# A change to a kernel

A Trainium2 kernel in raw Bass. Each change is traced through the code before it is run; then its result is given, and at the end why.

## The inputs

From the reference program:

~~~python
D_MODEL = 1024
BATCH = 1
SEQ = 256
DEPTH = 1
GRID_W = 64
CTX_LEN = 256
HEAD_DIM = 64
ROPE_THETA = 10000.0
NORM_EPS = 1e-6
F32 = jnp.float32
A_HEADS = 4
A_QK = HEAD_DIM
A_V = 2 * HEAD_DIM
A_QBLOCK = 128
B_HEADS = 4
B_DK = HEAD_DIM // 2
B_DV = HEAD_DIM
B_GATE_RANK = 16
B_GATE_TAU = 16.0
B_CHUNK = 64
C_HEADS = 4
C_DH = HEAD_DIM
NA_ROWS = 8
NA_COLS = 16
A_WIDTH = A_HEADS * A_V
B_WIDTH = B_HEADS * B_DV
C_WIDTH = C_HEADS * C_DH
MIX_WIDTH = A_WIDTH + B_WIDTH + C_WIDTH
IN_SIZES = (A_HEADS * 2 * A_QK, A_HEADS * 2 * A_QK, A_WIDTH,
            B_HEADS * B_DK, B_HEADS * B_DK, B_WIDTH, B_WIDTH, 2 * B_GATE_RANK,
            C_WIDTH, C_WIDTH, C_WIDTH)
IN_WIDTH = sum(IN_SIZES)
N_GROUPS = 4
EXPERTS_PER_GROUP = 8
N_EXPERTS = N_GROUPS * EXPERTS_PER_GROUP
TOP_K = 2
EXPERT_HIDDEN = 512
MOE_BLOCK = 128
DEPTH_2 = 2
CHUNK = 64
Q_BLOCK = 128
EPS = 1e-6
A_HEADS_2 = 8
A_NOPE = 64
A_ROPE = 32
A_VDIM = 64
A_QLORA = 256
A_KVLORA = 128
B_DIM = 64
POOL_CH = 64
def setup_inputs(seed=0):
    out = dict(first_inputs(seed))
    for name, value in second_inputs(seed + 1).items():
        if name != "x":
            out[name + "_2"] = value
    return out
def setup_inputs(seed=0):
    import zlib
    import numpy as np
    out = dict(_drawn_inputs(seed))
    spreads = {}
    factors = {'diff_sub_g': 3.909,
     'gla_b_decay': 3.305,
     'gla_norm_g': 5.83,
     'na_rel_bias': 50.343,
     'b_router_group': 7.248,
     'b_router_expert': 3.128,
     'q_norm_g_2': 3.09,
     'kv_norm_g_2': 3.105,
     'b_group_2': 8.0,
     'b_expert_2': 2.843,
     'final_g_2': 21.352,
     'pool_scale_2': 3.116}
    for name, (base, spread) in spreads.items():
        noise = np.random.default_rng([zlib.crc32(name.encode()), seed]).standard_normal(out[name].shape)
        drawn = base * np.exp(spread * noise) if base else spread * noise
        out[name] = jnp.asarray(drawn.astype(out[name].dtype))
    for name, factor in factors.items():
        out[name] = (out[name] * factor).astype(out[name].dtype)
    return out
~~~

## The kernel

This version passes the check below. Parts that the changes do not touch are left out, as marked.

~~~python
from contextlib import ExitStack
import numpy as np
import concourse.bass as bass
from concourse import mybir
F32 = mybir.dt.float32
I32 = mybir.dt.int32
ALU = mybir.AluOpType
ACT = mybir.ActivationFunctionType
AX = mybir.AxisListType.X
P = 128
D = 1024
KD = D // P
S = 256
NT = S // P
SLOT = 2048
HOME = 12
RING = 18
MORE = 3
ROUND = 6
UP = 4
TURN = RING // ROUND
NE = 32
NG = 4
EG = NE // NG
GRID = 64
GROUP = 4
W = 32
BIG = 1e30
EPS = 1e-6
LAM_INIT = 0.2
CONST_COLS = {"ident": P, "ones": P, "tri": P, "ones64": P, "slot64": P, "slot32": P, "slot128": P, "iota8": 80,
              "step1": 8, "step2": 8}
CONST1_COLS = {"rope_cos": 2 * 64, "rope_sin": 2 * 64, "nb_mask": GRID, "mask_fwd": 32, "mask_bwd": 32}
CONST2_COLS = {"rope_cos": 2 * 32, "rope_sin": 2 * 32, "chunk_mask": P, "strict_mask": P, "pool": 4 * 2 * S}
def offsets(cols):
    at, out = 0, {}
    for name, n in cols.items():
        out[name] = (at, n)
        at += n
    return out, at
def rope_table(n_tokens, dim, positions):
    inv = np.float32(10000.0) ** (-np.arange(16, dtype=np.float32) / np.float32(16))
    cos, sin = [], []
    for pos in positions:
        ang = pos.astype(np.float32)[:, None] * inv.astype(np.float32)
        cos += [np.cos(ang), np.cos(ang)]
        sin += [-np.sin(ang), np.sin(ang)]
    cos, sin = (np.concatenate(x, axis=1).astype(np.float32) for x in (cos, sin))
    tile = lambda t: t.reshape(n_tokens // P, P, dim).transpose(1, 0, 2).reshape(P, -1)
    return tile(cos), tile(sin)
def shape_constants():
    r = np.arange(P)
    t = np.arange(S)
    c = {
        "ident": np.eye(P),
        "ones": np.ones((P, P)),
        "tri": r[:, None] < r[None, :],
        "ones64": (r[:, None] // 64) == (r[None, :] // 64),
        "slot64": np.broadcast_to(r % 64, (P, P)),
        "slot32": np.broadcast_to(r % 32, (P, P)),
        "iota8": np.broadcast_to(np.arange(80) % 8, (P, 80)),
        "slot128": np.broadcast_to(r, (P, P)),
        "step1": np.broadcast_to(2 * np.arange(8) + 1, (P, 8)),
        "step2": np.broadcast_to(np.arange(8) + 1, (P, 8)),
    }
    cos, sin = rope_table(S, 64, [t // GRID, t % GRID])
    q = r % GRID
    start = np.clip(q - 8, 0, GRID - 16)
    k = np.arange(GRID)
    inside = (k[None, :] >= start[:, None]) & (k[None, :] < start[:, None] + 16)
    s32, t32 = r[:, None] % 32, np.arange(32)[None, :]
    c1 = {
        "rope_cos": cos, "rope_sin": sin, "nb_mask": np.where(inside, 0.0, -BIG),
        "mask_fwd": t32 >= s32, "mask_bwd": s32 >= t32,
    }
    cos, sin = rope_table(S, 32, [t])
    pool = np.zeros((4, S, S))
    for g, w in enumerate((2, 4, 8, 16)):
        for tt in range(S):
            lo = max(0, tt - w + 1)
            pool[g, lo:tt + 1, tt] = np.float32(1.0) / np.float32(min(tt + 1, w))
            pool[g, tt, tt] -= 1.0
    pool = pool.reshape(4, 2, P, S).transpose(2, 0, 1, 3).reshape(P, -1)
    c2 = {
        "rope_cos": cos, "rope_sin": sin,
        "chunk_mask": np.where(r[None, :] // 64 <= r[:, None] // 64, 0.0, -BIG),
        "strict_mask": np.where(r[None, :] < r[:, None], 0.0, -BIG),
        "pool": pool,
    }
    pack = lambda d, cols: np.concatenate([np.asarray(d[n], np.float32).reshape(P, -1) for n in cols], axis=1)
    return {"const0": pack(c, CONST_COLS), "const1": pack(c1, CONST1_COLS), "const2": pack(c2, CONST2_COLS)}
# ... lines 92 to 118 left out
sumsq mean sqrt_done xn x_T xT_v xT_s unit_mm unit_v unit_s rot_tile zero_done
# ... lines 120 to 126 left out
const2 params2 written scale lam lam_sums lam_exp router_w zero_tile ranked w_cur """.split()
# ... lines 128 to 137 left out
        self.sems, self.n = sems, {name: 0 for name in sems}
# ... lines 139 to 147 left out
        self.sems = plan.sems
# ... lines 149 to 165 left out
        self.sems, self.n, self.pos = sems, {"piece_used": 0, "up_used": 0, "down_used": 0}, 0
# ... lines 167 to 200 left out
def hybrid_kernel(nc, ins, out):
    first_pieces, second_pieces = straight_pieces()
    row_places, n_rows = offsets(ROWS)
    c0, n_c0 = offsets(CONST_COLS)
    c1, n_c1 = offsets(CONST1_COLS)
    c2, n_c2 = offsets(CONST2_COLS)
    with ExitStack() as ctx:
        def sb(name, cols, dt=F32, rows=P):
            return ctx.enter_context(nc.sbuf_tensor(name, [rows, cols], dt))[:, :]
        sems = {name: ctx.enter_context(nc.semaphore(name)) for name in SEMS}
# ... lines 211 to 220 left out
        C0 = {n: const0[:, a:a + w] for n, (a, w) in c0.items()}
        ident, ones, tri = C0["ident"], C0["ones"], C0["tri"]
        small = sb("small", 400)
        modT = small[:, 0:96].rearrange("p (j i) -> p j i", i=2)
        scaleT = small[:, 96:120].rearrange("p (n k) -> p n k", k=KD)
# ... lines 226 to 231 left out
        gain_pk = cols[:, 64:80].rearrange("p (l k) -> p l k", k=KD)
        norm2_pk, scale_pk, shift_pk = cols[:, 40:48], cols[:, 48:56], cols[:, 56:64].unsqueeze(2)
        psum = ctx.enter_context(nc.psum_tensor("psum", [P, 8, 512], F32))
        ps = [psum[:, b, :] for b in range(8)]
# ... lines 236 to 240 left out
        hTf = area(KD * 2 * S)
# ... lines 242 to 258 left out
        more = [arena[:, 16896 + SLOT * n:16896 + SLOT * n + SLOT] for n in range(MORE)]
        hT = hTf.rearrange("p (k n) -> p k n", k=KD)
        h2T = cxf.rearrange("p (k n) -> p k n", k=KD)
# ... lines 262 to 270 left out
        mixT = mixf.rearrange("p (k n) -> p k n", k=KD)
# ... lines 272 to 296 left out
        silu_sb, hid, hidT = work[:, 800:928], work[:, 928:1056], work[:, 1056:1184]
        y_sb = work[:, 1440:1952]
        gate_y = work[:, 1696:1952]
        raw = work[:, 1952:2464]
        got = work[:, 2464:2976]
        junk, junk2, cq_tmp = work[:, 2048:3072], psum[:, 4:6, :].rearrange("p b n -> p (b n)"), mixf[:, 0:256]
        router_w = arena[:, 15360:15648].rearrange("p (k n) -> p k n", k=KD)
        rt = arena[:, 15648:16896]
        ranks = rt[:, 1104:1104 + 4 * (NE + GROUP)].rearrange("p (r e) -> p r e", e=NE + GROUP)
        chosen = rt[:, 128:192].rearrange("p (t e) -> p t e", t=NT)
        lg = rt[:, 192:272].rearrange("p (t n) -> p t n", t=NT)
        lg5 = lg.rearrange("p t (r e) -> p t r e", e=EG)
        first5 = rt[:, 0:80].rearrange("p (t r e) -> p t r e", t=NT, e=EG)
        top5, mark5 = (rt[:, a:a + 10].rearrange("p (t r) -> p t r", t=NT) for a in (80, 90))
        top4, mark4 = (rt[:, a:a + 8].rearrange("p (t r) -> p t r", t=NT) for a in (100, 108))
        second4, rest4 = (rt[:, a:a + 64].rearrange("p (t g e) -> p t g e", t=NT, e=EG) for a in (272, 336))
        r4 = rt[:, 480:480 + 8 * 6].rearrange("p (n t g) -> p n t g", t=NT, g=NG)
        r1 = rt[:, 544:544 + 2 * 16].rearrange("p (n t) -> p n t", t=NT)
        extra_f = rt[0:1, 664:696]
# ... lines 316 to 321 stand in the diff
        gates_dram = [bias_dram[GRID * 28 * P + D * i:GRID * 28 * P + D * i + D] for i in range(4)]
        res_tmp = arena[:, 18432:19456]
        def lie(start, n):
            return arena[:, start:start + n]
        const2 = lie(4096, n_c2)
        C2 = {n: const2[:, a:a + w] for n, (a, w) in c2.items()}
        low = 4096 + n_c2
        cq = lie(low, 832).rearrange("p (t n) -> p t n", t=NT)
        pool_u = lie(low + 832, 512).rearrange("p (t n) -> p t n", t=NT)
        bqT = lie(low + 1344, 512).rearrange("p (h n) -> p h n", h=2)
        bkT = lie(low + 1856, 512).rearrange("p (h n) -> p h n", h=2)
        bv = lie(low + 2368, 512).rearrange("p (t n) -> p t n", t=NT)
        pool_dT = lie(low + 2880, 512).rearrange("p (c n) -> p c n", c=2)
        pool_w = lie(low + 3392, 128).rearrange("p (c n) -> p c n", c=2)
        st_z = lie(low + 3520, 1536).rearrange("p (m n) -> p m n", m=2)
        rot2a = lie(low + 5056, 256).rearrange("p (h n) -> p h n", h=8)
        rot2b = lie(low + 5312, 256).rearrange("p (h n) -> p h n", h=8)
        key_rot = lie(low + 5568, 64).rearrange("p (t n) -> p t n", t=NT)
        st_e = lie(14336, 1536).rearrange("p (m n) -> p m n", m=2)
# ... lines 341 to 366 left out
        def w_cols(slot, width):
            return piece_at(slot, KD * width).rearrange("p (k n) -> p k n", k=KD)
# ... lines 369 to 457 left out
        def attention_pe(pe, at, kinds, between=None, fill=None):
            items = items_of(kinds)
            def scores(i):
# ... lines 461 to 463 left out
                for m in range(2):
                    if kind == "mla":
                        q, k = q2T[0:96, 2 * g + m, P * t:P * t + P], k2T[0:96, 2 * g + m, 0:P * (t + 1)]
                    else:
                        k_all = knT if kind == "na" else kaT
                        r = slice(64 * m, 64 * m + 64)
# ... lines 470 to 472 left out
            def turns(i):
# ... lines 474 to 478 left out
                for m in range(1 if kind == "diff" else 2):
                    bank = turned_of(kind, i, m)
                    for c in range(keys_of(kind, t) // P):
                        mm = pe.transpose(bank[:, P * c:P * c + P], pr_of(kind)[:, i % 2, m, P * c:P * c + P], ident)
# ... lines 483 to 521 left out
        def attention_act(act, at, kinds, between=None):
# ... lines 523 to 535 left out
            def copies(i):
# ... lines 537 to 542 left out
                for m in range(1 if kind == "diff" else 2):
                    bank = turned_of(kind, i, m)
                    ins_ = act.activation(prT_of(kind)[:, group % 2, m, 0:c, P * t:P * t + P],
                                          bank[:, 0:P * c].rearrange("p (c n) -> p c n", c=c), ACT.Copy)
# ... lines 547 to 558 left out
        def attention_dve(dve, at, link, kinds, between=None):
            items = items_of(kinds)
            scale = {"na": 1.0, "diff": 0.125, "mla": 96.0 ** -0.5}
            def maxima(i):
# ... lines 563 to 568 left out
                if kind == "mla":
                    z = score_of(kind, i)[:, :, n - P:n]
                    link(dve.tensor_tensor(z, z,
                                           C2["chunk_mask"].unsqueeze(1).broadcast_to([P, 2, P]), ALU.add))
# ... lines 573 to 626 left out
        def residual_dve(dve, at, link, bank, done, gate=None, quarters=False, first=None):
            if done == "out_mm":
                at(done, 3)
            for t in range(NT):
# ... lines 631 to 637 left out
                if done == "out_mm" and t == NT - 1:
                    for n in range(2):
                        if n:
                            dve.wait_ge(*at(done))
                        half, src = slice(512 * n, 512 * n + 512), ps[bank + 2 * t + n]
# ... lines 643 to 655 left out
        def root_ahead_act(act):
            act.activation(cols[:, 88:89], ones[:, 0:1], ACT.Sqrt)
# ... lines 658 to 706 left out
        def norm_dve(dve, at, link, scale, shift, by_partition=False):
            rstd_dve(dve, at, link)
            for t in range(NT):
                dst, src = xn[:, t, :], X[:, t, :]
                if by_partition:
                    dst = dst.rearrange("q (k p) -> q k p", k=KD)
                    src = src.rearrange("q (p k) -> q k p", k=KD)
                dve.tensor_scalar(dst, src, rstd[:, t:t + 1], None, ALU.mult).then_inc(sems["xn"], 1)
            turned_dve(dve, at, scale, shift)
        def turned_dve(dve, at, scale, shift):
            for b in range(2):
                dve.wait_ge(*at.plus("x_T", b + 1))
                for k in (2 * b, 2 * b + 1):
                    src = ps[4 + b][:, S * (k % 2):S * (k % 2) + S]
                    if shift is None:
                        ins_ = dve.tensor_scalar(h2T[:, k, :], src, scale[:, k:k + 1], None, ALU.mult)
                    else:
                        ins_ = dve.tensor_scalar(h2T[:, k, :], src, scale[:, k:k + 1], shift[:, k, 0:1], ALU.mult, ALU.add)
                ins_.then_inc(sems["xT_v"], 1)
            at("x_T", 4)
# ... lines 727 to 729 left out
        def turned_act(act, at, scale, shift):
            for b in range(2, 4):
                act.wait_ge(*at.plus("x_T", b + 1))
                for k in (2 * b, 2 * b + 1):
                    src = ps[4 + b][:, S * (k % 2):S * (k % 2) + S]
                    ins_ = act.activation(h2T[:, k, :], src, ACT.Identity, scale=scale[:, k:k + 1],
                                          bias=0.0 if shift is None else shift[:, k, 0:1])
                ins_.then_inc(sems["xT_s"], 1)
            at("x_T", 4)
        def clear_pe(pe, at, adds):
            pe.wait_ge(*at("zero_tile"))
            at("resid", adds - NT)
            for t in range(NT):
                pe.wait_ge(*at("resid"))
                for b in range(2 * t, 2 * t + 2):
                    pe.matmul(ps[b], zeros, X[:, t, 0:512], start=True, stop=True)
        def idle_pe(pe, n, bank=6):
            for _ in range(n):
                pe.matmul(ps[bank], ident, const0[:, 0:512], start=True, stop=True)
        def idle_sum_pe(pe, n):
            for _ in range(n):
                pe.matmul(ps[0], zeros, const0[:, 0:512], start=False, stop=True, skip_group_check=True)
        def norm_pe(pe, at, idle):
            for t in range(NT):
                pe.wait_ge(*at("xn"))
                for b in range(4):
                    for k in (2 * b, 2 * b + 1):
                        o = S * (k % 2) + P * t
                        mm = pe.transpose(ps[4 + b][:, o:o + P], xn[:, t, P * k:P * k + P], ident)
                    if t == NT - 1:
                        mm.then_inc(sems["x_T"], 1)
            idle(1)
            pe.wait_ge(*at("xT_v", 2))
            pe.wait_ge(*at("xT_s", 2))
        def final_dve(dve, at, link):
            rstd_dve(dve, at, link)
# ... lines 766 to 775 stand in the diff
            r = ps[5][:, 0:3 * NE].rearrange("p (n e) -> p n e", e=NE)
            pe.matmul(r[:, 0, :], tri, chosen[:, 0, :], start=True, stop=True)
            pe.matmul(r[:, 1, :], tri, chosen[:, 1, :], start=True, stop=False)
            pe.matmul(r[:, 1, :], ones, chosen[:, 0, :], start=False, stop=True)
            for t in range(NT):
                mm = pe.matmul(r[:, 2, :], ones, chosen[:, t, :], start=(t == 0), stop=(t == 1))
# ... lines 782 to 787 stand in the diff
            act.activation(r1[:, 6, :], r1[:, 6, :], ACT.Exp).then_inc(sems["lg_exp"], 1)
        def route_dve(dve, at, link, which):
            def first_of(x, rows_, top, mark, where):
                wide = [P, NT, rows_, EG]
                flat = where.rearrange("p t r e -> p (t r e)")
                link(dve.tensor_reduce(top, x, AX, ALU.max))
                link(dve.tensor_tensor(where, x, top.unsqueeze(3).broadcast_to(wide), ALU.is_equal))
                link(dve.scalar_tensor_tensor(flat, flat, -16.0, C0["iota8"][:, 0:NT * rows_ * EG], ALU.mult, ALU.add))
                link(dve.tensor_reduce(mark, where, AX, ALU.min))
# ... lines 797 to 804 stand in the diff
            first_of(lg5, 1 + NG, top5, mark5, first5)
            link(dve.scalar_tensor_tensor(rest4, first5[:, :, 1:, :], -BIG, lg5[:, :, 1:, :], ALU.mult, ALU.add))
            first_of(rest4, NG, top4, mark4, second4)
            link(dve.tensor_tensor(rest4, first5[:, :, 1:, :], second4, ALU.add))
            dve.tensor_tensor(chosen.rearrange("p t (g e) -> p t g e", g=NG), rest4, group_marks(), ALU.mult)\
                .then_inc(sems["route"], 1)
            dve.tensor_tensor(r4[:, 1, :, :], lg[:, :, 0:NG], top5[:, :, 0:1].broadcast_to([P, NT, NG]), ALU.subtract)\
                .then_inc(sems["lg"], 1)
            dve.tensor_tensor(r4[:, 2, :, :], top5[:, :, 1:], first5[:, :, 0, 0:NG], ALU.mult)
            link(dve.tensor_tensor(r4[:, 3, :, :], top4, first5[:, :, 0, 0:NG], ALU.mult))
            link(dve.tensor_reduce(r1[:, 3:6:2, :], r4[:, 2:4, :, :], AX, ALU.add))
            dve.tensor_tensor(r1[:, 6, :], r1[:, 5, :], r1[:, 3, :], ALU.subtract).then_inc(sems["lg"], 1)
            dve.wait_ge(*at("route"))
            dve.wait_ge(*at("rank_mm"))
            r = ps[5][:, 0:3 * NE].rearrange("p (n e) -> p n e", e=NE)
            link(dve.scalar_tensor_tensor(chosen, r[:, 0:NT, :], 1.0, chosen, ALU.add, ALU.mult))
            if which == 1:
                link(dve.tensor_scalar(ranks[:, 0:NT, 0:NE], chosen, -1.0, None, ALU.add))
            else:
                for t in range(NT):
                    ins_ = dve.tensor_scalar(woven(ranks[:, t, 0:NE]), chosen[:, t, :].rearrange("p (g b e) -> p g b e", g=NG, b=NG),
                                             -1.0, None, ALU.add)
                link(ins_)
        def woven(x):
            return x.rearrange("p (b g e) -> p g b e", b=NG, g=NG)
        def group_marks():
            return first5[:, :, 0, 0:NG].unsqueeze(3).broadcast_to([P, NT, NG, EG])
        def route_gates_dve(dve, at, link, which):
            wide = lambda x: x.unsqueeze(2).unsqueeze(3).broadcast_to([P, NT, NG, EG])
# ... lines 834 to 843 left out
            if which == 1:
                link(dve.tensor_tensor(ranks[:, NT:, 0:NE].rearrange("p t (g e) -> p t g e", g=NG), rest4, group_marks(),
                                       ALU.mult))
            else:
                for t in range(NT):
                    ins_ = dve.tensor_tensor(woven(ranks[:, NT + t, 0:NE]), rest4[:, t].rearrange("p g (b e) -> p g b e", e=2),
                                             first5[:, t, 0, 0:NG].unsqueeze(2).unsqueeze(3).broadcast_to([P, NG, NG, 2]), ALU.mult)
                link(ins_)
        def extra_rounds_dve(dve, at, link, which):
            r = ps[5][:, 0:3 * NE].rearrange("p (n e) -> p n e", e=NE)
            at_once = experts_of(which)
            link(dve.tensor_scalar(extra_f, r[0:1, 2, :], 1.0 / W, None, ALU.mult))
            link(dve.tensor_tensor(extra_cmp, extra_f.unsqueeze(2).broadcast_to([1, NE, 8]),
                                   C0["step2"][0:1, :].unsqueeze(1).broadcast_to([1, NE, 8]), ALU.is_gt))
            link(dve.tensor_reduce(extra_f, extra_cmp, AX, ALU.add))
            if which == 1:
                dve.tensor_copy(extra[:, NE:NE + 1], extra_f[:, 0:1])
                link(dve.tensor_copy(extra[:, 0:NE], extra_f))
            else:
                link(dve.tensor_reduce(extra_m.rearrange("p (b g) -> p g b", b=NG),
                                       extra_f.rearrange("p (g b e) -> p g b e", g=NG, b=NG), AX, ALU.max))
                link(dve.tensor_copy(extra[:, 0:NE // at_once], extra_m[:, 0:NE // at_once]))
# ... lines 866 to 868 left out
        def next_extra(eng, name, own):
            place = slice(own, own + 1) if isinstance(own, int) else bass.ds(own, 1)
# ... lines 871 to 874 left out
        def each_round(eng, name, at, which, per_turn, round_, last_round=None, done=None, apart=0, counted=False):
            n_rounds = NE // experts_of(which)
# ... lines 877 to 899 left out
        def quadrant(j):
            return slice(W * j, W * j + W)
        U, Y, G, GT = ps[4], ps[5], ps[6], ps[7]
        def experts_pe(pe, at, plan, which, part):
# ... lines 904 to 910 left out
            stage = plan.stage(NE // at_once)
# ... lines 912 to 928 left out
            def turn_gathered():
                for b in range(blocks):
                    mm = pe.transpose(GT[:, P * b:P * b + P], raw[:, P * b:P * b + P], ident)
# ... lines 932 to 935 left out
            def turn_gates():
                for t in range(NT):
                    mm = pe.transpose(U[:, S + P * t:S + P * t + P], sel_gate[:, t, :], ident)
                mm.then_inc(sems["w_ct"], 1)
            def combine(half_done=None):
                for t in range(NT):
                    for n in range(n_col):
                        r = slice(w * n, w * n + w)
# ... lines 944 to 949 left out
            def up(turn, i):
                out_ = lambda j: U[quadrant(j), 0:2 * P].rearrange("p (u n) -> p u n", u=2)
                if which == 1:
                    for piece in range(4):
                        wt = slot_ready(turn, i, piece).rearrange("p (k u q n) -> p k u q n", k=2, u=2, q=4)
                        for kk in range(2):
                            k = 2 * piece + kk
                            for j in range(4):
                                mm = pe.matmul(out_(j), chosen_rows(k, 0), wt[:, kk, :, j, :],
                                               start=(k == 0), stop=(k == KD - 1))
                else:
                    for piece in range(4):
                        slot_ready(turn, i, piece)
                    for k in range(KD):
                        for j in range(4):
                            e, half = j // 2, j % 2
                            wt = pair_of(i, e)[:, :, S * k + P * half:S * k + P * half + P]
                            mm = pe.matmul(out_(j), chosen_rows(k, e), wt, start=(k == 0), stop=(k == KD - 1))
# ... lines 968 to 985 left out
            def round_(turn, i, own, last):
# ... lines 987 to 1004 left out
                pe.transpose(U[:, 0:P], hid, ident).then_inc(sems["w_ht"], 1)
# ... lines 1006 to 1021 left out
        def experts_act(act, at, which, part):
# ... lines 1023 to 1025 left out
            def gathered(count):
                act.wait_ge(sems["w_g"], count)
                act.activation(raw[:, 0:wide], G[:, 0:wide], ACT.Copy).then_inc(sems["w_raw"], 1)
            def round_(turn, i, own, last):
# ... lines 1030 to 1035 left out
                act.activation(hidT, U[:, 0:P], ACT.Copy).then_inc(sems["w_hsb"], 1)
                if which == 2:
                    act.wait_ge(sems["w_y"], v)
                    act.activation(y_sb[:, 0:wide], Y[:, 0:wide], ACT.Copy).then_inc(sems["w_ysb"], 1)
# ... lines 1040 to 1046 left out
        def experts_dve(dve, at, link, which, part, scale, shift):
# ... lines 1048 to 1052 left out
            ids = C0["slot32"][:, 0:W]
            it = now[:, 0:4 * at_once].rearrange("p (r e) -> p r e", e=at_once)
            split = lambda x: x[:, 0:P * blocks].rearrange("p (b j s) -> p b j s", b=blocks, s=w)
            by_chunk = lambda x: x.rearrange("p (j b) -> p b j", b=blocks).unsqueeze(3).broadcast_to([P, blocks, n_col, w])
# ... lines 1057 to 1060 left out
            def marks():
                for t in range(NT):
                    ins_ = dve.tensor_tensor(sel[:, t, 0:w].rearrange("p (e s) -> p e s", e=at_once),
                                             ids.unsqueeze(1).broadcast_to([P, at_once, W]),
                                             it[:, t, :].unsqueeze(2).broadcast_to([P, at_once, W]), ALU.is_equal)
                ins_.then_inc(sems["w_sel"], 1)
            def gates(count):
                dve.wait_ge(sems["w_sel"], count)
                for t in range(NT):
                    full = [P, n_col, at_once, W]
                    ins_ = dve.tensor_tensor(sel_gate[:, t, :].rearrange("p (n e s) -> p n e s", n=n_col, e=at_once),
                                             sel[:, t, 0:w].rearrange("p (e s) -> p e s", e=at_once).unsqueeze(1)
                                             .broadcast_to(full),
                                             it[:, NT + t, :].unsqueeze(1).unsqueeze(3).broadcast_to(full), ALU.mult)
# ... lines 1075 to 1144 left out
                           ap=[base.ap[0], (2 * S, 4), (S + P, 2), (1, 32)])
        def second_block_loads(sp, plan, straight):
            for layer in range(2):
                straight(second_pieces, layer)
                pairs = [NG * g + b for b in range(NG) for g in range(NG)]
                expert_loads(sp, plan, second_sources(layer), (sems["q_sb"], NT * (1 + layer)), 2 + layer, NT * (3 + 2 * layer),
                             pairs)
        def second_block_pool(pool, at):
            for layer in range(2):
                pool.wait_ge(sems["moe_mm"], 1 + layer)
                if layer == 0:
                    pool.wait_ge(*at("fin_x", NT))
                pool.dma_start(const2, ins["const2"]).then_inc(sems["const2"], 16)
                for m in range(2):
                    pool.dma_start(pool_w[64 * m:64 * m + 64, :, :], ins["pool_w_2"][layer]
                                   .rearrange("(c m) k n -> m k c n", m=2)[m]).then_inc(sems["pool_w"], 16)
                pool.wait_ge(*at("mixed"))
                for name, dst in (("w_group_2", router_w[:, :, 0:NG]), ("w_expert_2", router_w[:, :, NG:])):
                    pool.dma_start(dst, ins[name][layer].rearrange("(p k) n -> p k n", p=P)).then_inc(sems["router_w"], 16)
                for name, dst in (("b_group_2", router_b[:, 0:NG]), ("b_expert_2", router_b[:, NG:])):
                    pool.dma_start(dst, ins[name][layer:layer + 1, :].to_broadcast([P, dst.shape[1]]))\
                        .then_inc(sems["router_w"], 16)
                pool.memset(zeros, 0.0).then_inc(sems["zero_tile"], 1)
            pool.wait_ge(sems["up_used"], UP * (NE + NE // 2 + 1))
            pool.dma_start(final_g, ins["final_g_2"].rearrange("(o n) -> o n", o=1).to_broadcast([P, D]))\
                .then_inc(sems["final_gain"], 16)
        def second_block_pe(pe, at, plan, piece_ready):
            for layer in range(2):
                idle_pe(pe, 2 - layer)
                for n in (2 - layer, 2):
                    pe.wait_ge(*at("resid"))
                    idle_pe(pe, n)
                for _ in range(NT if layer == 0 else 0):
                    pe.wait_ge(*at("xg"))
                    idle_pe(pe, 1)
                norm_pe(pe, at, lambda n: idle_pe(pe, n, bank=0))
                slot = piece_ready(("win2", 0))
                w = w_cols(slot, WIN2_WIDTH[0])
                for part in range(2):
                    for c in range(2):
                        for k in range(KD):
                            col = 256 * part + P * c
                            mm = pe.matmul(ps[4 + part][:, S * c:S * c + S], w[:, k, col:col + P], h2T[:, k, :],
                                           start=(k == 0), stop=(k == KD - 1))
                    mm.then_inc(sems["p2_mm"], 1)
# ... lines 1190 to 1193 left out
                def tokens_mm(part):
                    for t in range(NT):
                        for k in range(KD):
                            mm = pe.matmul(ps[6 + part][:, S * t:S * t + S], h2T[:, k, P * t:P * t + P],
                                           w[:, k, S * part:S * part + S], start=(k == 0), stop=(k == KD - 1))
# ... lines 1199 to 1202 left out
                for t in range(NT):
                    for m in range(2):
                        for hp in range(2):
                            n = P * (t + 1)
                            r = slice(64 * m, 64 * m + 64)
# ... lines 1208 to 1223 left out
                for t in range(NT):
                    for k in range(KD):
                        mm = pe.matmul(ps[4 + t][:, 0:416], h2T[:, k, P * t:P * t + P], w[:, k, 0:416],
                                       start=(k == 0), stop=(k == KD - 1))
# ... lines 1228 to 1231 left out
                for b, (t, c) in enumerate(((0, 0), (1, 0), (1, 1))):
                    for h in range(4):
                        mm = pe.transpose(ps[b][:, P * h:P * h + P], st_block(st_e, h, t)[:, P * c:P * c + P], ident)
# ... lines 1235 to 1238 left out
                for g in range(4):
                    r = slice(64 * (g % 2), 64 * (g % 2) + 64)
# ... lines 1241 to 1254 left out
                for t in range(NT):
                    for c in range(3):
                        mm = pe.transpose(ps[4 + t][:, P * c:P * c + P], cq[:, t, P * c:P * c + P], ident)
# ... lines 1258 to 1276 left out
                for t in range(NT):
                    pe.wait_ge(*at("q_sb"))
                    pe.wait_ge(*at("kv_sb"))
                    for b in range(4):
                        src = q_tok if b < 2 else k_tok
                        for h in range(4):
                            mm = pe.transpose(ps[4 * t + b][0:96, P * h:P * h + P], src[:, t, 4 * (b % 2) + h, :], ident)
# ... lines 1284 to 1297 left out
        def second_block_act(act, at, link):
            for layer in range(2):
                (turned_act if layer == 0 else norm_act)(act, at, PT["norm1_g_2"][:, KD * layer:KD * layer + KD], None)
                act.wait_ge(*at("p2_mm"))
                act.activation(bqT.rearrange("p h n -> p (h n)"), ps[4], ACT.Copy, scale=0.125).then_inc(sems["p2_s"], 1)
# ... lines 1303 to 1309 left out
                act.activation(pool_dT.rearrange("p c n -> p (c n)"), ps[6], ACT.Copy).then_inc(sems["pool_ds"], 1)
                at("p2_mm", 3)
                for t in range(NT):
                    act.wait_ge(*at("p2_mm"))
                    act.activation(cq[:, t, :], ps[4 + t][:, 0:416], ACT.Copy).then_inc(sems["p2_s"], 1)
# ... lines 1315 to 1319 left out
                for b, (t, c) in enumerate(((0, 0), (1, 0), (1, 1))):
                    ins_ = act.activation(st_pT[:, :, c, P * t:P * t + P], ps[b].rearrange("p (h n) -> p h n", h=4), ACT.Copy)
# ... lines 1322 to 1324 left out
                for t in range(NT):
                    act.wait_ge(*at("kv_mm"))
                    kv = psum[:, 4 * t + 2:4 * t + 4, :].rearrange("p b n -> p (b n)").rearrange("p (h u n) -> p h u n", h=8, u=2)
                    act.activation(k_tok[:, t, :, 0:64], kv[:, :, 0, :], ACT.Copy)
                    act.activation(v2[:, t, :, :], kv[:, :, 1, :], ACT.Copy).then_inc(sems["kv_sb"], 1)
                for t in range(NT):
                    for b in range(2):
                        act.wait_ge(*at.plus("head_T", 4 * t + b + 1))
                        act.activation(q2T[0:96, 4 * b:4 * b + 4, P * t:P * t + P],
                                       ps[4 * t + b][0:96, :].rearrange("p (h n) -> p h n", h=4), ACT.Copy)\
# ... lines 1335 to 1340 left out
        def second_block_dve(dve, at, link):
            for layer in range(2):
                if layer == 0:
                    turned_dve(dve, at, PT["norm1_g_2"][:, 0:KD], None)
                    gain_dve(dve)
                else:
                    norm_dve(dve, at, link, PT["norm1_g_2"][:, KD:2 * KD], None)
# ... lines 1348 to 1353 left out
                mask = C2["strict_mask"].unsqueeze(1).broadcast_to([P, 2, P])
# ... lines 1355 to 1365 left out
                for t in range(NT):
                    for h in range(4):
                        n = P * (t + 1)
                        ins_ = dve.tensor_tensor_scan(st_block(st_s, h, t)[:, ::-1], ones[:, 0:1].broadcast_to([P, n]),
# ... lines 1370 to 1406 left out
                for t in range(NT):
                    dve.wait_ge(*at("q_mm"))
                    q = psum[:, 4 * t:4 * t + 2, :].rearrange("p b n -> p (b n)")[:, 0:768].rearrange("p (h n) -> p h n", h=8)
                    cos = C2["rope_cos"][:, 32 * t:32 * t + 32].unsqueeze(1).broadcast_to([P, 8, 32])
                    sin = C2["rope_sin"][:, 32 * t:32 * t + 32]
                    dve.tensor_copy(q_tok[:, t, :, 0:64], q[:, :, 0:64])
                    for b in range(2):
                        dve.tensor_tensor(rot2b[:, :, 16 * b:16 * b + 16], q[:, :, 80 - 16 * b:96 - 16 * b],
                                          sin[:, 16 * b:16 * b + 16].unsqueeze(1).broadcast_to([P, 8, 16]), ALU.mult)
                    dve.tensor_copy(k_tok[:, t, :, 64:96], key_rot[:, t, :].unsqueeze(1).broadcast_to([P, 8, 32]))
# ... lines 1417 to 1430 left out
                dve.wait_ge(*at("router_w", 64))
# ... lines 1432 to 1457 left out
        def _(pool):
# ... lines 1459 to 1471 left out
            pool.dma_start(router_b[:, 0:NG], ins["b_router_group"].to_broadcast([P, NG])).then_inc(sems["params2"], 16)
            pool.dma_start(router_b[:, NG:NG + NE], ins["b_router_expert"].to_broadcast([P, NE])).then_inc(sems["params2"], 16)
# ... lines 1474 to 1485 left out
            for dram, part in zip(gates_dram, (2, 5, 4, 3)):
                pool.dma_start(dram.rearrange("(k p) -> p k", p=P), modT[:, KD * part:KD * part + KD, 0],
# ... lines 1488 to 1491 left out
                    off = (7 * h + 3 - r) * P + 63
                    pitch = 28 * P - 1
                    src = bias_dram[off:off + GRID * pitch].rearrange("(q n) -> q n", n=pitch)[:, 0:4 * P]\
                        .rearrange("q (k c) -> q k c", k=4)[:, :, 0:GRID]
                    pool.dma_start(nb_bias[64 * (r % 2):64 * (r % 2) + 64, r // 2, h, :]
                                   .rearrange("q (k c) -> q k c", k=4), src).then_inc(sems["loaded_bias"], 16)
            pool.wait_ge(sems["loaded_bias"], 64 + 16 * 16)
            for t in range(NT):
                b4 = nb_bias[:, t, :, :].rearrange("p h (k c) -> p (h k) c", c=GRID)
                pool.tensor_tensor(b4, b4, C1["nb_mask"].unsqueeze(1).broadcast_to([P, 16, GRID]), ALU.add)\
                    .then_inc(sems["bias_masked"], 1)
            pool.wait_ge(sems["gate_row"], 64)
            for dram, dst in zip(gates_dram[2:], (scale_pk, shift_pk[:, :, 0])):
                pool.dma_start(dst, dram.rearrange("(p k) -> p k", p=P)).then_inc(sems["rows_pk"], 16)
            pool.wait_ge(sems["pv_sb"], 2)
            pool.dma_start(gate_sb, gates_dram[0].rearrange("(o n) -> o n", o=1).to_broadcast([P, D]))\
                .then_inc(sems["gate_mix_in"], 16)
            pool.wait_ge(*at("mixed"))
            pool.dma_start(router_w[:, :, 0:NG], ins["w_router_group"][0].rearrange("(p k) n -> p k n", p=P))\
                .then_inc(sems["router_w"], 16)
            pool.dma_start(router_w[:, :, NG:], ins["w_router_expert"][0].rearrange("(p k) n -> p k n", p=P))\
                .then_inc(sems["router_w"], 16)
            pool.memset(zeros, 0.0).then_inc(sems["zero_tile"], 1)
            pool.wait_ge(*at("logits"))
            for n in range(4):
                pool.dma_start(gate_y[W * n:W * n + W, :], gates_dram[1][S * n:S * n + S].rearrange("(o n) -> o n", o=1)
                               .to_broadcast([W, S])).then_inc(sems["gate_moe_in"], 16)
            pool.wait_ge(sems["up_used"], UP)
            pool.dma_start(final_g, ins["final_g"].rearrange("(o n) -> o n", o=1).to_broadcast([P, D]))                .then_inc(sems["final_gain"], 16)
            second_block_pool(pool, at)
        @block.tensor
        def _(pe):
            at = Tally(sems)
            plan = Ring(sems)
            for name in ("pe", "pe_more"):
                windows[name] = counter(pe, f"window_{name}")
            def piece_ready(piece):
                slot, sem, value, _ = plan.place(dmas_of(piece))
                pe.wait_ge(sem, value)
                return slot
            def turn(dst, src):
                return pe.transpose(dst, src, ident[0:src.shape[0], 0:src.shape[0]])
            pe.wait_ge(sems["params"], PARAMS)
            turn(ps[4][:, 0:n_rows], rows[0:n_rows, :]).then_inc(sems["c_T"], 1)
# ... lines 1536 to 1559 left out
            def tokens_turn(chunks):
                for k in chunks:
                    if k >= 4:
                        pe.wait_ge(sems["xT_v" if k % 2 == 0 else "xT_s"], (k - 4) // 2 + 1)
# ... lines 1564 to 1566 left out
                    mm.then_inc(sems["x_T"], 1)
# ... lines 1568 to 1571 left out
            tokens_turn(range(4, KD))
            pe.wait_ge(*at("xT_v", 4))
            pe.wait_ge(*at("xT_s", 4))
# ... lines 1575 to 1578 left out
            for n, (kind, of, what, i, who) in enumerate(UNITS):
                if kind != "X" and of != piece:
                    if 2 <= of <= 5:
                        modulate(next(mods))
                    if of == 5:
# ... lines 1584 to 1586 left out
                        for d in range(2):
                            for g in range(4):
                                r = slice(32 * g, 32 * g + 32)
# ... lines 1590 to 1597 left out
                if what == "gb":
                    for k in range(KD):
                        for g in range(4):
                            mm = pe.matmul(bank[32 * g:32 * g + 32, 0:P], w[:, k, 0:32], hT[:, k, P * g:P * g + P],
                                           start=(k == 0), stop=(k == KD - 1))
                elif kind == "T":
                    col, m, tokens = where[what]
                    for k in range(KD):
                        mm = pe.matmul(bank[0:m, 0:tokens], w[:, k, col + P * i:col + P * i + m], hT[:, k, 0:tokens],
                                       start=(k == 0), stop=(k == KD - 1))
                elif kind == "K":
                    for k in range(KD):
                        mm = pe.matmul(bank, hT[:, k, P * i:P * i + P], w[:, k, :], start=(k == 0), stop=(k == KD - 1))
# ... lines 1611 to 1631 left out
            for d in range(2):
                pe.wait_ge(*at("gla_qk"))
                blocks_mm(square(slice(0, P), d, P - P * d, P), d, "l0", "l0", P * d, P - P * d, P)
                for u in range(2):
                    o = P * u
                    key, query = 64 * d, 64 - 64 * d
                    blocks_mm(square(slice(key, key + 64), u, o + query, 64), d, "l1", "l1", o + key, o + query, 64)
                    for v in range(2):
                        key, query = 64 * v + 32 * d, 64 * v + 32 - 32 * d
                        blocks_mm(square(slice(key, key + 32), u, o + query, 32), d, "l2", "l2", o + key, o + query, 32)
                    for j in range(4):
                        a = 32 * j
                        rows_ = slice(a, a + 32)
# ... lines 1645 to 1656 left out
            def between_na(i):
                if i == -1:
                    gla_values_pe(pe, at)
                if i == 0:
                    pe.wait_ge(*at("o_sq"))
                    for t in range(NT):
                        for b in range(2):
                            o = S + 4 * t + 2 * b
                            mm = pe.matmul(ps[6][:, o:o + 2], gl_s[:, b, P * t:P * t + P], C0["ones64"][:, 0:P:64],
                                           start=True, stop=True)
                    mm.then_inc(sems["gla_ss"], 1)
                if i == 3:
                    pe.wait_ge(*at("gla_sqrt"))
                    pe.wait_ge(*at.plus("pv_sb", 1))
                    for t in range(NT):
                        for h in range(4):
                            rows_ = slice(64 * (h % 2), 64 * (h % 2) + 64)
                            mm = pe.matmul(ps[6 + h // 2][rows_, S + P * t:S + P * t + P],
                                           gl_r[:, 4 * t + h:4 * t + h + 1].broadcast_to([P, 64]), ident,
# ... lines 1676 to 1680 left out
            for b in range(2):
                mm = pe.matmul(ps[6 + b], ones, oS[:, 2 * b:2 * b + 2, :].rearrange("p h n -> p (h n)"), start=True, stop=True)
# ... lines 1683 to 1694 left out
        def _(act):
# ... lines 1696 to 1709 left out
            act.dma_start(gain_pk, ins["norm2_g_2"].rearrange("l (p k) -> p l k", k=KD)).then_inc(sems["params"], 16)
            act.dma_start(norm2_pk, ins["norm2_g"].rearrange("l (p k) -> p (l k)", k=KD)).then_inc(sems["params"], 16)
# ... lines 1712 to 1725 left out
            def mod_copy(j):
# ... lines 1727 to 1729 left out
                act.activation(mod_row[:, j % 2, :], ps[j % 2][:, 0:P], ACT.Copy).then_inc(sems["mod_row"], 1)
# ... lines 1731 to 1733 left out
            for k in range(1, KD, 2):
                act.wait_ge(sems["x_T"], k + 1)
                link(act.activation(hT[:, k, 0:S], ps[4 + k % 4][:, 0:S], ACT.Identity,
                                    bias=modT[:, k, 0:1], scale=scaleT[:, 0, k:k + 1]))
                act.activation(hT[:, k, S:2 * S], ps[4 + k % 4][:, S:2 * S], ACT.Identity,
                               bias=modT[:, k, 1:2], scale=scaleT[:, 1, k:k + 1]).then_inc(sems["xT_s"], 1)
            at("x_T", KD)
# ... lines 1741 to 1759 left out
            for n, (kind, of, what, i, who) in enumerate(UNITS):
# ... lines 1761 to 1775 left out
                if kind == "X":
                    dst = qaT if what == "qa" else kaT
                    ins_ = act.activation(dst[:, :, P * i:P * i + P], bank.rearrange("p (c n) -> p c n", c=4), ACT.Copy)
                elif what == "qb":
                    ins_ = act.activation(qbT, bank[:, 0:S], ACT.Copy, scale=32.0 ** -0.5)
                elif what == "gb":
                    ins_ = act.activation(glow[:, 0:P], bank[:, 0:P], ACT.Copy)
                elif what == "rb":
                    ins_ = act.activation(rT[:, i, :], bank[:, 0:S], ACT.Silu)
                elif what == "qn":
                    ins_ = act.activation(qnT[:, i, :], bank[:, 0:S], ACT.Copy, scale=0.125)
                elif what == "kn":
                    ins_ = act.activation(knT[:, i, :], bank, ACT.Copy)
                else:
                    ins_ = act.activation(va[:, i, :], bank, ACT.Copy)
# ... lines 1791 to 1794 left out
            for h in range(4):
                act.activation(ctT[h].rearrange("p s n -> p (s n)"), ps[4 + h], ACT.Copy).then_inc(sems["c_sb"], 1)
# ... lines 1797 to 1813 left out
        def _(dve):
# ... lines 1815 to 1831 left out
            def mod_columns(j):
                dve.wait_ge(*at("mod_t"))
                dve.tensor_tensor(modT[:, 4 * j:4 * j + 4, :],
                                  ps[2 + j % 2][:, 0:P].rearrange("p (g i) -> p g i", i=32)[:, :, 0:2],
                                  PT["b_mod"][:, 4 * j:4 * j + 4].unsqueeze(2).broadcast_to([P, 4, 2]), ALU.add)\
# ... lines 1837 to 1840 left out
            for i in range(2):
                link(dve.tensor_scalar(scaleT[:, i, :], modT[:, KD:2 * KD, i], 1.0, None, ALU.add))
                link(dve.tensor_tensor(scaleT[:, i, :], scaleT[:, i, :], PT["norm1_g"], ALU.mult))
            dve.sem_inc(sems["scale"], 1)
            for k in range(0, KD, 2):
                dve.wait_ge(sems["x_T"], k + 1)
                link(dve.tensor_scalar(hT[:, k, 0:S], ps[4 + k % 4][:, 0:S], scaleT[:, 0, k:k + 1], modT[:, k, 0:1],
                                       ALU.mult, ALU.add))
                dve.tensor_scalar(hT[:, k, S:2 * S], ps[4 + k % 4][:, S:2 * S], scaleT[:, 1, k:k + 1],
                                  modT[:, k, 1:2], ALU.mult, ALU.add).then_inc(sems["xT_v"], 1)
            at("x_T", KD)
# ... lines 1852 to 1857 left out
            def rotate(bank, tile):
                cos = C1["rope_cos"][:, 64 * tile:64 * tile + 64].unsqueeze(1).broadcast_to([P, 8, 64])
# ... lines 1860 to 1862 left out
                for b in range(2):
                    dve.tensor_tensor(b4[:, :, :, b, :], x4[:, :, :, 1 - b, :],
                                      s4[:, :, b, :].unsqueeze(1).broadcast_to([P, 8, 2, 16]), ALU.mult)
                return cos
            def gates():
# ... lines 1868 to 1875 left out
                for d in range(2):
                    for s in range(2):
                        ins_ = dve.tensor_tensor_scan(pre[:, d, s, :], ones[:, 0:1].broadcast_to([P, S]),
# ... lines 1879 to 1883 left out
            def decayed(d):
# ... lines 1885 to 1887 left out
                for lv in range(4):
# ... lines 1889 to 1891 left out
                    link(dve.tensor_tensor(dif[:, lv, :].rearrange("p (b n) -> p b n", n=blk), v,
                                           v[:, :, mid:mid + 1].broadcast_to([P, S // blk, blk]), ALU.subtract))
# ... lines 1894 to 1974 left out
            link(dve.tensor_tensor(b4.rearrange("p h u n -> p (h u) n"), b4.rearrange("p h u n -> p (h u) n"),
                                   C1["mask_bwd"].unsqueeze(1).broadcast_to([P, 8, 32]), ALU.mult))
            dve.wait_ge(*at("at_sb"))
            for j in range(4):
                rows_ = slice(32 * j, 32 * j + 32)
                dg = diagonals(rows_, 32 * j)
                ins_ = dve.tensor_tensor(dg, dg, C1["mask_fwd"][rows_, :].unsqueeze(1).unsqueeze(1)
                                         .broadcast_to([32, 4, 2, 32]), ALU.mult)
            link(ins_)
            for j in range(4):
                rows_ = slice(32 * j, 32 * j + 32)
# ... lines 1986 to 2025 left out
            at("router_w", 32)
# ... lines 2027 to 2034 left out
def kernel(**inputs):
    import concourse.bacc as bacc
    from concourse.bass_utils import run_bass_kernel_spmd
    arrays = {n: np.ascontiguousarray(inputs[n]) for n in INS}
# ... lines 2039 to 2046 left out
~~~

## The check

Each version is built for the chip and then run in the instruction-level simulator with its race detector on. The run must end, and the outputs must be finite and agree with the reference within bounds. A version can fail by a data race, a semaphore race, a deadlock, NaN or inf, wrong values, a read of memory that it has not written, or a refusal by the build. The simulator fills memory that was never written with NaN and refuses most reads of bytes that still belong to an earlier tile.

## Change 1, to the kernel above

~~~diff
--- before.py
+++ after.py
@@ -316,6 +316,7 @@
         extra_cmp = rt[0:1, 704:960].rearrange("p (e j) -> p e j", j=8)
         extra = ctx.enter_context(nc.sbuf_tensor("extra", [1, NE + 1], I32))
         zeros = rt[:, 960:1088]
+        lgT = rt[:, 704:960]
         extra_m = rt[0:1, 1088:1104]
         final_g = arena[:, 19456:20480]
         gate_sb = vbf[:, D:2 * D]
@@ -766,10 +767,18 @@
             gain_dve(dve)
         def route_pe(pe, at, which):
             pe.wait_ge(*at("router_w", 32 if which == 1 else 64))
+            halves = [ps[4][0:NG + NE, 0:S], ps[6][64:64 + NG + NE, 0:S]]
+            for k in range(KD):
+                mm = pe.matmul(halves[k % 2], router_w[:, k, :], h2T[:, k, :], start=(k < 2), stop=(k >= KD - 2))
+                if k >= KD - 2:
+                    mm.then_inc(sems["x_T"], 1)
+            pe.wait_ge(*at("xT_s"))
+            pe.wait_ge(*at("xT_v"))
             for t in range(NT):
-                for k in range(KD):
-                    mm = pe.matmul(ps[4][:, 64 * t:64 * t + NG + NE], h2T[:, k, P * t:P * t + P], router_w[:, k, :],
-                                   start=(k == 0), stop=(k == KD - 1))
+                for m in range(2):
+                    r = slice(64 * m, 64 * m + NG + NE)
+                    mm = pe.matmul(ps[7][:, 64 * t:64 * t + NG + NE], lgT[r, P * t:P * t + P], ident[r, r],
+                                   start=(m == 0), stop=(m == 1))
             mm.then_inc(sems["logits"], 1)
             idle_sum_pe(pe, 3)
             pe.wait_ge(*at("route"))
@@ -782,6 +791,9 @@
             mm.then_inc(sems["rank_mm"], 1)
             idle_sum_pe(pe, 1)
         def route_act(act, at):
+            act.wait_ge(*at("x_T"))
+            act.activation(lgT[0:NG + NE, :], ps[4][0:NG + NE, 0:S], ACT.Copy).then_inc(sems["xT_s"], 1)
+            at("x_T")
             act.wait_ge(*at("lg"))
             act.activation(r4[:, 1, :, :], r4[:, 1, :, :], ACT.Exp).then_inc(sems["lg_exp"], 1)
             act.wait_ge(*at("lg"))
@@ -797,8 +809,10 @@
                 link(dve.tensor_tensor(where, where, mark.unsqueeze(3).broadcast_to(wide), ALU.is_equal))
             dve.memset(ranks[:, :, NE:], -1.0)
             link(dve.memset(lg[:, :, NG:EG], -BIG))
+            dve.wait_ge(*at("x_T", 2))
+            dve.tensor_copy(lgT[64:64 + NG + NE, :], ps[6][64:64 + NG + NE, 0:S]).then_inc(sems["xT_v"], 1)
             dve.wait_ge(*at("logits"))
-            src = ps[4][:, 0:128].rearrange("p (t n) -> p t n", t=NT)
+            src = ps[7][:, 0:128].rearrange("p (t n) -> p t n", t=NT)
             bias = router_b.unsqueeze(1).broadcast_to([P, NT, NG + NE])
             dve.tensor_tensor(lg[:, :, 0:NG], src[:, :, 0:NG], bias[:, :, 0:NG], ALU.add)
             link(dve.tensor_tensor(lg[:, :, EG:EG + NE], src[:, :, NG:NG + NE], bias[:, :, NG:], ALU.add))
~~~

### Trace

1. The diff, in order.
 - Hunk 1: `lgT = rt[:, 704:960]`, 256 fp32 columns, the same bytes as `extra_cmp` on partition 0.
 - Hunk 2, `route_pe`: eight matmuls into `ps[4][0:36]` and `ps[6][64:100]`; two increments of `x_T`; waits on `xT_s` and `xT_v`; four matmuls from `lgT` into `ps[7]`.
 - Hunk 3, `route_act`: waits on `x_T`, copies `ps[4]` to `lgT[0:36]`, increments `xT_s`, and advances its tally once more.
 - Hunk 4, `route_dve`: waits on `x_T` for 2, copies `ps[6]` to `lgT[64:100]`, increments `xT_v`, and reads the logits from `ps[7]`.

2. Shapes of the first product. `router_w[:, k, :]` is [128, 36], stationary. `h2T[:, k, :]` is [128, 256], moving. The output is [36, 256]. Trips k=0 and k=1 start the two groups; k=2 (middle) accumulates into `ps[4]`; k=6 and k=7 stop them. Each group receives four k values. The second output starts at partition 64, a legal column tile, and 36 columns fit from there. 256 fp32 values are 1024 bytes, inside one bank. The groups lie in different banks, so neither start clears the other's bits.

3. Are banks 4, 6 and 7 free? `norm_pe` transposes into `ps[4]` to `ps[7]`, then waits for 2 of `xT_v` and 2 of `xT_s`. Those counts cover the reads of banks 4 and 5 by Vector and of banks 6 and 7 by Scalar. The new writes follow these waits. The residual sums in banks 0 to 3 are not touched.

4. Do the counts agree? Let the value of `x_T` after the norm be b. Trip k=6 gives b+1 and k=7 gives b+2. `turned_act` ends with `at("x_T", 4)`, so Scalar waits for b+1 and then tallies to b+2. Vector tallies `at("x_T", 2)`, hence b+2. Both increments come from matmuls, which the Trainium skill page on TensorE says complete in program order, so b+1 means that the `ps[4]` group is complete. PE waits for one more of each of `xT_s` and `xT_v`, matching the two copies. Later norm waits begin from the raised tallies. The visible absolute waits on these semaphores belong to the opening of the kernel. The full call sequence is left out; nothing printed disagrees.

5. Can the exchange deadlock? PE issues both `x_T` increments before it waits. Scalar reaches its copy before waiting on `lg`; Vector reaches its copy before waiting on `logits`. Neither copy needs the result of the second product. The printed order closes this suspicion.

6. Who writes `lgT` before PE reads it? Rows 0:36 come from Scalar over all 256 columns; rows 64:100 come from Vector over all 256 columns. The matmul slices are exactly those rows, with columns 0:128 and 128:256. Rows 36:64 and 100:128 are never read. The copies have one PSUM input and an SBUF output, both fp32. Partition starts of 0 and 64 are suitable.

7. Does `lgT` collide with `extra_cmp`? Vector writes `extra_cmp` after waiting on `logits`, which the last reader of `lgT` increments. At the next routing, PE work downstream of Vector precedes the `x_T` increment that Scalar waits on. `lg` is at 192:272, `r1` at 544:576, `extra_f` at 664:696 and `zeros` starts at 960, all outside. `st_e` ends at arena column 15872, while `lgT` starts at 16352. The reuse is separated in place or order by the printed lines.

8. Values of the second product. For t=0, m=0, `lgT[0:36, 0:128]` is stationary and `ident[0:36, 0:36]` moving, giving [128, 36]. For m=1, `ident[64:100, 64:100]` is also a 36-square identity. With start on m=0 and accumulation on m=1, the result is the sum over even and odd k. For t=1 the columns are 64:100, and its start clears bits only, so the finished t=0 data stay. The consumer reads columns 0:128 of bank 7 as two groups of 64, using the first 36 of each. The arithmetic is right apart from fp32 rounding order. The unwritten gap columns are not selected.

9. Are the writes into bank 7 ordered in the array? The lines are `r = slice(64 * m, 64 * m + NG + NE)` and `pe.matmul(ps[7][:, 64 * t:...], lgT[r, ...], ident[r, r], ...)`. Operand starts pick the row position: m=0 begins at row 0 and m=1 at row 64. With 36 rows each, they occupy separate row groups. Both outputs cover partitions 0 to 127 of bank 7. The Trainium skill page on PSUM says that different row tiles may not access one bank at the same time, that software must synchronise them, and that such writes into one bank and quadrant raise a collision. The TensorE page says that matmuls on distinct row groups run concurrently, starting about 4 ns apart.

10. Does anything separate them? The waits on `xT_s` and `xT_v` stand before the loop over t. Between m=0 and m=1 there is neither a wait nor an increment; the only increment follows t=1, m=1. In-order completion is not exclusion from overlap. The sequence row 0, row 64, row 0, row 64 gives three adjacent changes of row tile in the same bank. Here the second also accumulates onto the first's very addresses, all four quadrants included. This suspicion stays open.

11. Do the new column tiles share that fault? `halves` uses full 128-row contraction and banks 4 and 6, so no separate row tiles meet there. Scalar reads bank 4 after its last matmul while PE may write only bank 6. Vector reads bank 6 after k=7, and PE writes bank 7 only after both copies. Later use of bank 7 as `GT` follows Vector's routing work. Those cross-engine bank accesses are separated.

12. Weighing. Counts, coverage, arithmetic and buffer reuse hold. The remaining fault is the pair of row tiles writing one region of bank 7 with nothing between them, a PSUM bank conflict by the stated hardware rule. Its appearance depends on whether the race check follows row tiles within the TensorE queue; if it does not, the result should be correct. The forecast leans narrowly to a bank conflict.

Verdict before the run: it fails with a data race (chance of passing: 45 in 100).

### Result

The version failed with a data race.

~~~text
PsumBankConflict: PSUM bank conflict (core 0): PE WRITE(psum) and the earlier PE WRITE(psum) both use PSUM bank 7, partitions 0-31, and nothing orders them: the earlier instruction is PE instruction #1018 and engine PE is only synchronized with PE instructions through #1017. PSUM collision: two Tensor Engine matmuls from different row tiles (stationary operands at SBUF partitions 0 and 64, tiling mode 64x128) write the same PSUM bank quadrant (partitions 0-127 and 0-127) without ordering. The PE array runs different row tiles of one tiling mode concurrently; on trn2 this is NRT error 1004 (PSUM_COLLISION) at 4 or more fp32 columns per matmul and silently wrong sums at 1-2 columns.
Prior Instruction I-2032 :  PE Matmult wait:S[xT_v]>=7 out=[dt.float32@psum_set+3584:[[4096, 128], [1, 36]]] in=[dt.float32@const0_sb_set:[[992, 36], [1, 36]], dt.float32@store_set+40928:[[47616, 36], [1, 128]]] start_tensor_calc=True stop_tensor_calc=False tile_size=(64, 128) tile_position=(0, 0) 
Current Instruction I-2033 :  PE Matmult out=[dt.float32@psum_set+3584:[[4096, 128], [1, 36]]] in=[dt.float32@const0_sb_set+63552:[[992, 36], [1, 36]], dt.float32@store_set+3088352:[[47616, 36], [1, 128]]] start_tensor_calc=False stop_tensor_calc=True tile_size=(64, 128) tile_position=(64, 0) 
~~~

## Trying a fix

Steps 9 and 10 found it: PE #1018 and its successor are m=0 and m=1 from `lgT[r, ...]`, row positions 0 and 64, both writing bank 7. A repair must supply one row tile: contract all 128 rows, choose the half by `ident[:, r]`, and fill every `lgT` row.

~~~diff
--- before.py
+++ after.py
@@ -778,5 +778,5 @@
                 for m in range(2):
                     r = slice(64 * m, 64 * m + NG + NE)
-                    mm = pe.matmul(ps[7][:, 64 * t:64 * t + NG + NE], lgT[r, P * t:P * t + P], ident[r, r],
+                    mm = pe.matmul(ps[7][:, 64 * t:64 * t + NG + NE], lgT[:, P * t:P * t + P], ident[:, r],
                                    start=(m == 0), stop=(m == 1))
             mm.then_inc(sems["logits"], 1)
@@ -793,5 +793,5 @@
         def route_act(act, at):
             act.wait_ge(*at("x_T"))
-            act.activation(lgT[0:NG + NE, :], ps[4][0:NG + NE, 0:S], ACT.Copy).then_inc(sems["xT_s"], 1)
+            act.activation(lgT[0:64, :], ps[4][0:64, 0:S], ACT.Copy).then_inc(sems["xT_s"], 1)
             at("x_T")
             act.wait_ge(*at("lg"))
@@ -811,5 +811,5 @@
             link(dve.memset(lg[:, :, NG:EG], -BIG))
             dve.wait_ge(*at("x_T", 2))
-            dve.tensor_copy(lgT[64:64 + NG + NE, :], ps[6][64:64 + NG + NE, 0:S]).then_inc(sems["xT_v"], 1)
+            dve.tensor_copy(lgT[64:P, :], ps[6][64:P, 0:S]).then_inc(sems["xT_v"], 1)
             dve.wait_ge(*at("logits"))
             src = ps[7][:, 0:128].rearrange("p (t n) -> p t n", t=NT)
~~~

All four matmuls now use one full-height row tile, so queue order suffices. Rows 36:64 and 100:128 take finite leftovers of `norm_pe`'s transposes, which `ident[:, r]` multiplies by zero. Counts and columns stay as they were. The risks are a left-out write that puts NaN in those PSUM rows, a left-out owner of the added `lgT` rows, and a tally fault hidden by the first stop; none shows in print. Chance of passing: 82 in 100.

The patched version passed the check.

The run confirms that one row position cures the fault at its source and that no second fault showed in the check; the patch was not run on a chip. No wait is added. One row tile is not the only repair, as the try said it must be: a wait on the completion of the matmul before at each change of row tile, or a bank of its own for each row tile with the sum taken afterwards, would also keep the writes apart. That rows 36:64 and 100:128 hold leftovers of `norm_pe` rests on a left-out call sequence. The pass shows that no NaN reached the outputs. Finite leftovers are now a requirement, because a NaN times the zero in `ident[:, r]` is still NaN.

## Why change 1 failed

The deciding rule is in the message and in the Trainium skill on PSUM: different row tiles may not write one bank quadrant at once, and software must order them. Before the change, each logits matmul contracted all 128 rows of `h2T`, so there was a single row tile and queue order was enough.

A chip would be harmed too: the skill reports a measured error 1004 at four or more columns, and this has 36. This kernel on a chip is not run.

The trace in hindsight. The forecast was right. Steps 9 and 10 decided it: they named the two row positions, bank 7, all four quadrants, and the absence of a wait between `m` = 0 and `m` = 1.

The result settles the doubt in step 12: the check does follow row tiles within the TensorE queue. Step 4 rested partly on a call sequence that is left out, and step 11's remark on later use of `GT` rests on expert code only partly printed. The coverage found in step 6 fitted 36-row slices; the patched version reads all 128 rows of `lgT`, so it widens both copies. It keeps the first product and the tallies.

To carry over. When matmuls take operands that start at different partitions, as the pieces of a split contraction do, check whether they are different row tiles writing one PSUM bank quadrant with no wait between them. Disjoint columns of the bank do not make this safe. If they are widened or merged to full height, check that every row now read has been written with finite values, even where its weight is zero.
